# A change to a kernel

A Trainium2 kernel in Tile. Each change is traced through the code before it is run; then its result is given, and at the end why.

## The inputs

From the reference program:

~~~python
D_MODEL = 1024
BATCH = 1
SEQ = 1024
DEPTH = 1
ATT_HEAD_DIM = 64
D_ATT = D_MODEL // 2
N_ATT_HEADS = D_ATT // ATT_HEAD_DIM
D_CONV = D_MODEL // 2
N_CONV_GROUPS = 8
CONV_WIDTH = 31
Q_BLOCK = 128
LN_EPS = 1e-5
GATE_INIT_STD = 0.02
DEEPNORM_ALPHA = (2 * DEPTH) ** 0.25
DEEPNORM_BETA = (8 * DEPTH) ** -0.25
IN_WIDTHS = (D_ATT, D_ATT, D_ATT, D_ATT, D_CONV, D_CONV, D_CONV, D_MODEL, D_MODEL)
D_IN = sum(IN_WIDTHS)
_first_inputs = first_inputs
_narrow_inputs = first_inputs
DEPTH_2 = 2
NORM_EPS = 1e-5
N_EVEN = (DEPTH_2 + 1) // 2
N_ODD = DEPTH_2 // 2
POOL_WINDOWS = (2, 4, 8, 16)
N_POOL_GROUPS = len(POOL_WINDOWS)
POOL_WIDTH = D_MODEL
POOL_GC = POOL_WIDTH // N_POOL_GROUPS
CONV_WIDTH_2 = D_MODEL
CONV_K = 3
EVEN_WIDTH = POOL_WIDTH + CONV_WIDTH_2
EVEN_IN = POOL_WIDTH + 3 * CONV_WIDTH_2 + EVEN_WIDTH
HEAD_DIM = 64
N_HEADS = D_MODEL // HEAD_DIM
N_KV_HEADS = 2
GROUP = N_HEADS // N_KV_HEADS
ATTN_WIDTH = N_HEADS * HEAD_DIM
WINDOW = 128
CHUNK = 64
def setup_inputs(seed=0):
    out = dict(first_inputs(seed))
    for name, value in second_inputs(seed + 1).items():
        if name != "x":
            out[name + "_2"] = value
    for name, value in third_inputs(seed + 2).items():
        if name != "x":
            out[name + "_3"] = value
    return out
def setup_inputs(seed=0):
    import zlib
    import numpy as np
    out = dict(_drawn_inputs(seed))
    spreads = {}
    factors = {'b_out_odd_2': 8.0, 'conv_b_3': 2.735, 'ple_norm_w_3': 4.041}
    for name, (base, spread) in spreads.items():
        noise = np.random.default_rng([zlib.crc32(name.encode()), seed]).standard_normal(out[name].shape)
        drawn = base * np.exp(spread * noise) if base else spread * noise
        out[name] = __import__('jax').numpy.asarray(drawn.astype(out[name].dtype))
    for name, factor in factors.items():
        out[name] = (out[name] * factor).astype(out[name].dtype)
    return out
~~~

## The kernel

This version passes the check below. Parts that the changes do not touch are left out, as marked.

~~~python
import math
from contextlib import ExitStack, contextmanager
import numpy as np
import concourse.bass as bass
import concourse.tile as tile
from concourse import mybir
F32 = mybir.dt.float32
F32R = mybir.dt.float32r
BF16 = mybir.dt.bfloat16
I32 = mybir.dt.int32
AF = mybir.ActivationFunctionType
ALU = mybir.AluOpType
# ... lines 13 to 15 left out
S = 1024
D = 1024
HALF = 512
# ... lines 19 to 27 left out
def halves():
    return ((0, slice(0, HALF)), (1, slice(HALF, S)))
def half(h):
    return slice(h * HALF, (h + 1) * HALF)
# ... lines 32 to 51 left out
class Core:
    def __init__(self, ctx, tc, I):
        self.tc, self.nc, self.I = tc, tc.nc, I
        nc = self.nc
        self.cp = ctx.enter_context(tc.tile_pool(name="consts", bufs=1))
        self.wp = ctx.enter_context(tc.tile_pool(name="weights", bufs=3))
        self.pp = ctx.enter_context(tc.tile_pool(name="psum", bufs=4, space=PSUM))
# ... lines 59 to 64 left out
    def constants(self):
        nc = self.nc
        self.ident = self.const("ident", (128, 128))
        self.ones = self.cp.tile([128, 128], F32, name="ones")
        nc.gpsimd.memset(self.ones, 1.0)
        self.identb = self.cp.tile([128, 128], BF16, name="identb")
        nc.gpsimd.tensor_copy(self.identb, self.ident)
    def n(self, base):
        self.uid += 1
        return f"{base}_{self.uid}"
    @contextmanager
    def pool(self, name, bufs=1, side=None):
# ... lines 77 to 80 left out
    def const(self, name, shape, dt=F32, pool=None):
        t = (pool or self.cp).tile(list(shape), dt, name=name)
        self.nc.sync.dma_start(t, self.I[name])
        return t
    def mm_bank(self):
        return self.pp.tile([128, HALF], F32, tag="mm", name=self.n("mm"), bufs=3)
    def aux_bank(self):
        return self.pp.tile([128, HALF], F32, tag="aux", name=self.n("aux"), bufs=2)
# ... lines 89 to 102 left out
        ps = self.mm_bank()
        for i in range(n):
            nc.tensor.matmul(ps[:, 0:128], a, a, start=i == 0, stop=i == n - 1)
    def split_into(self, src, hi, lo, eng=None):
        self.nc.scalar.copy(hi, src)
        (eng or self.nc.gpsimd).tensor_sub(lo, src, hi.bitcast(F32))
    def mm3(self, ps, w, x, half, first=True, last=True, cols=slice(None)):
        hi, lo = w
        n, total = 0, 3 * x.n
        for k in range(x.n):
            xh, xl = x.at(k, half)
            for a, b in ((hi, xh), (hi, xl), (lo, xh)):
                ins = self.nc.tensor.matmul(ps, a[:, k, :], b[:, cols], start=first and n == 0, stop=last and n == total - 1).ins
                if self.pin is not None:
                    self.after(ins, self.pin)
                    self.pin = None
                n += 1
            if self.hooks and k in (x.n // 2 - 1, x.n - 1):
                self.mark = ins
# ... lines 122 to 124 left out
    def dense(self, srcs, x, evac, group=1):
        self.dense_list([(src, lambda hf, ps, i=i: evac(i, hf, ps)) for i, src in enumerate(srcs)], x, group)
    def dense_list(self, items, x, group=1):
        load = lambda its: [self.weight(src, x.n, 128) for src, _ in its]
        for g in range(0, len(items), group):
# ... lines 130 to 136 left out
            for h in range(2):
                for w, (_, evac) in zip(loaded, its):
                    self.one(w, x, h, evac)
    def dense_half(self, srcs, x, evac, h, cols=slice(0, HALF), eng=None):
        for i, src in enumerate(srcs):
            self.one(self.weight(src, x.n, 128, eng), x, h, lambda hf, ps, i=i: evac(i, ps), cols)
    def one(self, w, x, h, evac, cols=slice(0, HALF)):
        ps = self.mm_bank()[:, 0:cols.stop - cols.start]
        self.mm3(ps, w, x, h, cols=cols)
        evac(h, ps)
        self.tick()
    def tick(self):
        for _ in range(min(self.rate, len(self.bg))):
# ... lines 150 to 153 left out
    def tables(self, name):
        pre = self.nc.scalar.preload_act_table_set(name).ins
        for i in self.users:
            self.after(pre, i)
        self.pre, self.users = pre, []
    def after(self, ins, first):
        self.tc.add_manual_dep(ins, first.name, mybir.DependencyInfo(mybir.DependencyClass.NoSync, mybir.DependencyReason.DATA), reason="tables")
    def act(self, out, in_, func, **kw):
        ins = self.nc.scalar.activation(out, in_, func, **kw).ins
        if self.pre is not None:
            self.after(ins, self.pre)
        self.users.append(ins)
    def in_turn(self, ins):
        if self.mark is not None:
            self.after(ins.ins, self.mark)
            self.turned = ins.ins
    def rsqrt(self, pool, v, n):
# ... lines 171 to 177 left out
        for _ in range(3):
            a, z = t(), t()
            nc.vector.scalar_tensor_tensor(a, y, -0.5, y, op0=ALU.mult, op1=ALU.mult)
            nc.vector.tensor_mul(a, a, v)
            nc.vector.scalar_tensor_tensor(z, a, 1.5, y, op0=ALU.add, op1=ALU.mult)
            y = z
        return y
    def exp(self, pool, x):
        nc, shape = self.nc, list(x.shape)
        n, t = (pool.tile(shape, F32, name=self.n("exp")) for _ in range(2))
        b = pool.tile(shape, I32, name=self.n("expb"))
        ts = nc.vector.tensor_scalar
        ts(n, x, 1.0 / math.log(2.0), 1000.0, op0=ALU.mult, op1=ALU.min)
        ts(n, n, -1000.0, ROUND, op0=ALU.max, op1=ALU.add)
        nc.vector.tensor_scalar_add(n, n, -ROUND)
        for c in LN2:
            nc.vector.scalar_tensor_tensor(x, n, -c, x, op0=ALU.mult, op1=ALU.add)
        ts(x, x, 1.0, -1.0, op0=ALU.min, op1=ALU.max)
        self.act(t, x, AF.Tanh, scale=0.5)
        ts(x, t, -1.0, 1.0, op0=ALU.mult, op1=ALU.add)
        nc.vector.reciprocal(x, x)
        nc.vector.scalar_tensor_tensor(x, t, 1.0, x, op0=ALU.add, op1=ALU.mult)
# ... lines 200 to 205 stand in the diff
    def stat_bank(self):
        self.turn = (self.turn + 1) % len(self.stat_tags)
        tag = self.stat_tags[self.turn]
        return self.aux_bank() if tag == "aux" else self.pp.tile([128, HALF], F32, tag="stat", name=self.n("stat"), bufs=1)
    def col_sums(self, ps, at, accs, n=4):
        for b in range(n):
            for i, acc in enumerate(accs):
                self.in_turn(self.nc.tensor.matmul(ps[:, at + b:at + b + 1], acc[:, b * 128:(b + 1) * 128], self.ones[:, 0:1],
                                                   start=i == 0, stop=i == len(accs) - 1))
    def spread(self, pool, col, tag, n=4, bufs=2):
        ps = self.stat_bank()
        for b in range(n):
            self.in_turn(self.nc.tensor.matmul(ps[:, b * 128:(b + 1) * 128], col[:, b:b + 1].to_broadcast([128, 128]),
                                               self.ident, start=True, stop=True))
        row = pool.tile([128, n * 128], F32, tag=tag, name=self.n(tag), bufs=bufs)
        self.nc.scalar.copy(row, ps[:, :n * 128])
        return row
    def inverse_rms(self, pool, accs, eps, dim, n=4):
        ps = self.stat_bank()
        self.col_sums(ps, 0, accs, n)
        v = pool.tile([128, n], F32, tag=f"rmsv{n}", name=self.n("rmsv"), bufs=2)
        self.nc.vector.tensor_scalar(v, ps[:, 0:n], 1.0 / dim, eps, op0=ALU.mult, op1=ALU.add)
        return self.rsqrt(pool, v, n)
class Squares:
    def __init__(self, K, pool, n=HALF, tag="sq", bufs=2, key=0, engines=None):
        self.engines = engines or (K.nc.vector, K.nc.gpsimd)
        self.K, self.pool, self.n, self.tag, self.bufs, self.key, self.accs, self.count = K, pool, n, tag, bufs, key, [], 0
    def add(self, src, scale=1.0):
        K, nc = self.K, self.K.nc
        T = lambda tag, bufs: self.pool.tile([128, self.n], F32, tag=tag, name=K.n(tag), bufs=bufs)
        i = self.count % 2
        if self.count < 2:
            self.accs.append(T(f"{self.tag}{self.key}{i}", 1))
            nc.scalar.activation(self.accs[i], src, AF.Square, scale=scale)
        else:
            sq = T(self.tag, self.bufs)
# ... lines 242 to 248 left out
    def __init__(self, K, tmp, y, gcol, eps, keys=(0, 1)):
        self.K, self.tmp, self.y, self.gcol, self.eps, self.keys = K, tmp, y, gcol, eps, keys
# ... lines 251 to 258 left out
        K = self.K
        self.row[hf] = K.spread(K.ypools[0], K.inverse_rms(self.tmp, self.acc[hf].total(), self.eps, D), "row")
def block1(K, hold, g0, then):
# ... lines 262 to 265 left out
    K.spill = {}
    K.tables("sigmoid_and_others")
    es1, ex = ExitStack(), ExitStack()
    p1, px = left(es1, "p1"), right(ex, "px")
    x = Act(K, 8, "x", (px, px))
    bin_ = p1.tile([128, 44], F32, name="b_in")
    with K.pool("pr") as pr:
        K.warm(37)
        K.first = [K.weight_tiles(8, 128) for _ in range(2)]
        def weight(i, ks):
            raw, hi, lo = (t[:, ks] for t in K.first[i])
            nc.sync.dma_start(raw, w_in[(20, 16)[i]][:, ks])
            K.split_into(raw, hi, lo, nc.vector)
        def put(ks, hf):
            for k in ks:
                raw = pr.tile([128, HALF], F32, name=f"xraw{k}{hf}")
                nc.sync.dma_start(raw, I["xT"][k][:, half(hf)])
                x.put(k, hf, raw, nc.vector)
        a, b = slice(0, 4), slice(4, 8)
        weight(0, a)
        put([0], 0)
        weight(1, a)
        put([1, 2, 3], 0)
        weight(0, b)
        weight(1, b)
        put(range(4, 8), 0)
# ... lines 292 to 301 stand in the diff
        K.stat_tags = "stat",
        cz, az = attention1(K, pb, bin_, x, v, mask)
    es1.close()
    K.stat_tags = "stat", "aux"
    el = ExitStack()
    if True:
        pl = left(el, "pl")
        lng, lnb = K.const("ln_g", (128, 8), pool=pl), K.const("ln_b", (128, 8), pool=pl)
        with ExitStack() as em:
            pm = left(em, "pm")
            m = Act(K, 8, "m", (pm, pm))
            with K.pool("pz") as pz:
                merge(K, pm, pz, m, cz, az)
            ex.close()
            hp = right(hold, "h")
            h = [hp.tile([128, S], F32, name=f"h{e}") for e in range(8)]
            K.ypools = [right(hold, "ya"), None]
            n0 = Norm(K, pl, K.activation(), g0, 1e-5, keys=(0, 0))
            ln = [LayerNorm(K, pl, D, 1e-5, bufs=4, engines=e) for e in (None, (nc.vector, nc.vector))]
            w_out = [I["w_out"][e] for e in range(8)]
            cross = {}
# ... lines 323 to 348 left out
            def finish(hf, engines=None):
                t = [a[:, half(hf)] for a in h]
                sg, rows = Squares(K, pl, bufs=4, key="g", engines=engines), []
# ... lines 352 to 354 left out
                def factors():
# ... lines 356 to 359 left out
                    T = lambda: pl.tile([128, 4], F32, tag="rmsv", name=K.n("rmsv"), bufs=5)
                    v, q, u = T(), T(), T()
# ... lines 362 to 367 left out
                    rows.extend([r, K.rsqrt(pl, u, 4)])
                def scale():
                    r = K.spread(pl, rows[0], "lnrow", bufs=1)
# ... lines 371 to 375 left out
                def row():
                    n0.row[hf] = K.spread(K.ypools[0], rows[1], "row")
# ... lines 378 to 383 left out
        K.ypools[1] = right(hold, "yb")
        center, factors, scale, row = finish(1, (nc.vector, nc.vector))
        K.hooks, K.pinned = [center] + wait(5) + [factors] + wait(1) + [scale] + wait(2) + [row], True
        more = then(h, n0)
        K.pinned = False
        el.close()
    return h, n0, more
class LayerNorm:
    def __init__(self, K, pool, dim, eps, n=HALF, bufs=2, engines=None):
        self.engines = engines
        self.K, self.pool, self.dim, self.eps, self.n, self.bufs, self.count = K, pool, dim, eps, n, bufs, 0
    def add(self, t, eng=None):
        K, nc = self.K, self.K.nc
# ... lines 397 to 405 left out
    def center(self, t, more=None):
        K, nc = self.K, self.K.nc
        row = K.stat_bank()[:, :self.n]
        K.in_turn(nc.tensor.matmul(row, K.ones, self.s, start=True, stop=True))
        self.sq = Squares(K, self.pool, self.n, "sq", self.bufs, engines=self.engines)
        for e, a in enumerate(t):
# ... lines 412 to 419 left out
def spilled(K, name, j, hs, t):
    if (name, j) not in K.spill:
        K.spill[name, j] = K.dp.tile([128, S], F32, name=K.n("sp_" + name))
    K.nc.sync.dma_start(K.spill[name, j][:, hs], t)
def projections(K, pa, bin_, x, v):
    nc, I = K.nc, K.I
    w_in = I["w_in"]
    cw = K.const("conv_w", (128, 4, 31), pool=pa)
    cb = K.const("conv_b", (128, 4), pool=pa)
    bv = K.const("b_v", (128, 512), pool=pa)
    items = []
    def conv_tile(j):
        sb = pa.tile([128, S], F32, tag="sig", name=K.n("sig"), bufs=3)
        cpad = pa.tile([128, 30 + S], F32, tag="cpad", name=K.n("cpad"), bufs=4)
        nc.gpsimd.memset(cpad[:, :30], 0.0)
        o = pa.tile([128, S], F32, tag="co", name=K.n("co"), bufs=2)
        def evb(hf, ps):
            K.act(sb[:, half(hf)], ps, AF.Sigmoid, bias=bin_[:, 20 + j:21 + j])
        def eva(hf, ps):
            nc.vector.scalar_tensor_tensor(cpad[:, 30 + hf * HALF:30 + (hf + 1) * HALF], ps, bin_[:, 16 + j:17 + j],
                                           sb[:, half(hf)], op0=ALU.add, op1=ALU.mult)
            if hf == 1:
                K.bg.append(first)
                K.bg.extend(lambda tap=tap: tapped(tap) for tap in range(29, -1, -1))
                K.bg.append(lambda: spilled(K, "conv", j, slice(0, S), o))
        def first():
            nc.vector.tensor_scalar(o, cpad[:, 30:30 + S], cw[:, j, 30:31], cb[:, j:j + 1], op0=ALU.mult, op1=ALU.add)
        def tapped(tap):
            nc.vector.scalar_tensor_tensor(o, cpad[:, tap:tap + S], cw[:, j, tap:tap + 1], o, op0=ALU.mult, op1=ALU.add)
        items.append((w_in[20 + j], evb))
        items.append((w_in[16 + j], eva))
    K.rate = 4
    for j in range(4):
        conv_tile(j)
    for hf in range(2):
        ps = [K.mm_bank() for _ in range(2)]
        for k in range(8):
            for (_, wh, wl), p in zip(K.first, ps):
                xh, xl = x.at(k, hf)
                for n, (a, b) in enumerate(((wh, xh), (wh, xl), (wl, xh))):
                    nc.tensor.matmul(p, a[:, k, :], b, start=k + n == 0, stop=k + n == 9)
        for p, (_, evac) in zip(ps, items):
            evac(hf, p)
    K.dense_list(items[2:], x)
    for c in range(2):
        wa, wb = K.weight(I["w_v"][c, 0], 4, 256), K.weight(I["w_v"][c, 1], 4, 256)
        for tb in range(8):
            ps = K.mm_bank()
            n = 0
            for k in range(8):
                wh, wl = (wa, wb)[k // 4]
                xh, xl = x.at(k, tb // 4)
                ts = slice(tb % 4 * 128, (tb % 4 + 1) * 128)
                for a, b in ((xh, wh), (xl, wh), (xh, wl)):
                    nc.tensor.matmul(ps[:, :256], a[:, ts], b[:, k % 4, :], start=n == 0, stop=n == 23)
                    n += 1
            nc.vector.tensor_add(v[:, tb, c * 256:(c + 1) * 256], ps[:, :256], bv[:, c * 256:(c + 1) * 256])
            K.tick()
    def gate(name, col):
        def ev(i, hf, ps):
            t = pa.tile([128, HALF], F32, tag="gt", name=K.n("gt"), bufs=3)
            g = pa.tile([128, HALF], F32, tag="gs", name=K.n("gs"), bufs=2)
# ... lines 482 to 489 left out
def conv_branch(K, pb):
    nc = K.nc
    lg, lb = K.const("conv_ln_g", (128, 4), pool=pb), K.const("conv_ln_b", (128, 4), pool=pb)
    Q = 256
    T = lambda tag, bufs: pb.tile([128, Q], F32, tag=tag, name=K.n(tag), bufs=bufs)
    def stretch(q):
        hs, ln, t = slice(q * Q, (q + 1) * Q), LayerNorm(K, pb, 512, 1e-5, Q, 1), []
        def load():
            for j in range(4):
                t.append(T("lnt", 4))
# ... lines 500 to 504 left out
        def gated(j):
# ... lines 506 to 508 left out
            z, g = T("sq", 1), T("lnsum", 1)
# ... lines 510 to 518 left out
    return [s for q in range(S // Q) for s in stretch(q)]
def attention1(K, pb, bin_, x, v, mask):
    nc, I = K.nc, K.I
    w_in = I["w_in"]
    b8 = pb.tile([128, 4], F32, name="b8")
    nc.vector.tensor_scalar_mul(b8, bin_[:, 0:4], 0.125)
    qk = {}
    def project(name, p):
        hi = pb.tile([128, S], F32R, tag=name + "h", name=K.n(name + "h"), bufs=2)
        lo = pb.tile([128, S], F32R, tag=name + "l", name=K.n(name + "l"), bufs=2)
        qk[name, p] = (hi, lo)
        def ev(_, hf, ps):
            hs = half(hf)
            f = pb.tile([128, HALF], F32, tag="qkf", name=K.n("qkf"), bufs=2)
# ... lines 533 to 538 left out
    def gate(i):
        def ev(_, hf, ps):
            t = pb.tile([128, HALF], F32, tag="gt", name=K.n("gt"), bufs=1)
# ... lines 542 to 546 left out
    K.bg += conv_branch(K, pb)
    late = []
    K.rate = 2
    for p in range(4):
# ... lines 551 to 554 left out
        (qh, ql), (kh, kl) = qk["q", p], qk["k", p]
        for n in range(8):
            tb = n if p < 3 else 7 - n
            with K.tc.high_priority(offset=2000):
                o = attention_step(K, pb, p, tb, qh, ql, kh, kl, v, mask, o if n % 4 else None)
                if n % 4 == 3:
                    hs = half(tb // 4)
                    zt = pb.tile([128, HALF], F32, tag="zt", name=K.n("zt"), bufs=1)
# ... lines 563 to 566 left out
                    else:
                        late.append((tb // 4, zt))
# ... lines 569 to 571 left out
    def gated(c):
        a = Act(K, 4, None, None)
        a.t = {(j, hf): x.t[2 * j + hf, c] for j in range(4) for hf in range(2)}
        return a
    def load(a, name, j, tag):
        t = pb.tile([128, S], F32, tag=tag, name=K.n("ld"), bufs=4)
        nc.sync.dma_start(t, K.spill[name, j])
        for hf in (1, 0):
            a.put(j, hf, t[:, half(hf)], nc.vector)
    cz, az = gated(0), gated(1)
    for j in range(4):
        load(cz, "cz", j, "e")
    for j in range(3):
        load(az, "az", j, "z")
    for hf, t in late:
        az.put(3, hf, t, nc.vector)
    return cz, az
def attention_step(K, pb, p, tb, qh, ql, kh, kl, v, mask, o):
    nc = K.nc
    L = (tb + 1) * 128
# ... lines 592 to 612 stand in the diff
        nc.vector.tensor_tensor(e[:, :L], e[:, :L], z[:, :L], op=ALU.max)
        nc.vector.tensor_tensor_scan(e[:, rev], e[:, rev], e[:, rev], 0.0, op0=ALU.add, op1=ALU.bypass)
        nc.vector.tensor_sub(z[:, :L], z[:, :L], e[:, :L])
        K.act(z[:, :L], z[:, :L], AF.Exp)
        wt = pb.tile([128, 8, 128], F32, tag="wt", name=K.n("wt"), bufs=3)
        for s0 in range(0, tb + 1, 4):
            ns = min(4, tb + 1 - s0)
            pt = K.tp_bank()
            for i in range(ns):
                nc.tensor.transpose(pt[:, i * 128:(i + 1) * 128], z[:, (s0 + i) * 128:(s0 + i + 1) * 128], K.ident)
            src = pt[:, :ns * 128].rearrange("p (a b) -> p a b", b=128)
            if hh == 0:
                nc.scalar.copy(wt[:, s0:s0 + ns, :], src)
            else:
                nc.vector.tensor_copy(wt[:, s0:s0 + ns, :], src)
        wts.append(wt)
    if o is None:
        o = K.mm_bank()
    oc = slice((tb % 4) * 128, (tb % 4) * 128 + 128)
    for sb in range(tb + 1):
        for hh in range(2):
            hd = 2 * p + hh
            nc.tensor.matmul(o[hh * 64:hh * 64 + 64, oc], v[:, sb, hd * 64:hd * 64 + 64], wts[hh][:, sb, :],
                             start=sb == 0, stop=sb == tb)
    return o
def merge(K, pm, pz, m, cz, az):
    nc, I = K.nc, K.I
    K.tables("sigmoid_and_others")
    b2 = K.const("b_conv_proj", (128, 8), pool=pm)
# ... lines 642 to 645 left out
        ps = {}
# ... lines 647 to 663 left out
def even(K, h, norm, pe):
# ... lines 665 to 667 left out
    cw = K.const("conv_w_2", (128, 8, 3), pool=pe)
    psc = K.const("pool_scale_2", (128, 8), pool=pe)
    ic = K.const("pool_count", (128, 4, 16), pool=pe)
    row2, sz, wp, up = {}, {}, {}, {}
    def silu_z(j):
        def ev(hf, ps):
            if hf == 0 and j not in sz:
                sz[j] = pe.tile([128, S], F32, tag="sz", name=K.n("sz"), bufs=2)
# ... lines 676 to 686 left out
    def padded():
        t = pe.tile([128, 16 + S], F32, tag="up", name=K.n("up"), bufs=3)
# ... lines 689 to 696 left out
    def pooled_group(g, pg, m):
        w = 2 << g
        pl = []
        for i in range(2):
# ... lines 701 to 704 left out
            while sh < w:
                n = padded()
                nc.vector.tensor_add(n[:, 16:], s[:, 16:], s[:, 16 - sh:16 + S - sh])
# ... lines 708 to 713 left out
            hi = pg.tile([128, S], F32R, tag="plh", name=K.n("plh"), bufs=2)
            lo = pg.tile([128, S], F32R, tag="pll", name=K.n("pll"), bufs=2)
# ... lines 716 to 735 left out
    def conv_tile(j, m):
        cu = pe.tile([128, 16 + S], F32, tag="up", name=K.n("cu"), bufs=3)
        t = pe.tile([128, 16 + S], F32, tag="up", name=K.n("cv"), bufs=3)
        nc.gpsimd.memset(cu[:, 14:16], 0.0)
        def evc(_, hf, ps):
            nc.vector.tensor_mul(t[:, half(hf)], ps, row2[hf])
        def evh(_, hf, ps):
# ... lines 743 to 748 left out
        def evb(_, hf, ps):
# ... lines 750 to 763 left out
    sz[2] = third.enter_context(K.pool("pt", side="right")).tile([128, S], F32, name="sz2")
# ... lines 765 to 791 left out
def rope_tables(K, pool):
    nc, I = K.nc, K.I
    cs = pool.tile([128, S], F32, name="rope_c")
    sn = pool.tile([128, S], F32, name="rope_s")
    f = K.const("rope_freq", (128, 2), pool=pool)
    pi = pool.tile([128, S], I32, name="rope_i")
    nc.sync.dma_start(pi, I["positions_2"].to_broadcast([128, S]))
# ... lines 799 to 808 left out
    K.act(cs, cs, AF.Sin, scale=0.5)
# ... lines 810 to 812 left out
class Odd:
    def __init__(self, K, h, norm, po, pq, rope):
        nc = K.nc
        self.K, self.h, self.norm, self.po, self.pq, self.rope = K, h, norm, po, pq, rope
        self.bo = K.const("b_in_odd_2", (128, 18), pool=po)
        self.sink = K.const("attn_sinks_2", (128, 8, 2), pool=po)
# ... lines 819 to 821 left out
        self.mask = po.tile([128, 4, 256], BF16, name="swmask")
        m32 = K.const("sw_mask", (128, 256), pool=pq)
        for i in range(4):
            nc.vector.tensor_copy(self.mask[:, i, :], m32)
        nc.vector.memset(self.mask[:, 0, 0:128], NEG)
# ... lines 827 to 830 left out
        self.K.nc.scalar.activation(f, f, AF.Identity, scale=scale, bias=b)
        return f
    def gate(self, j):
        K, nc = self.K, self.K.nc
        def ev(hf, ps):
            if hf == 0:
                self.z[j] = self.po.tile([128, S], F32, tag="z", name=K.n("z"), bufs=2)
# ... lines 838 to 844 left out
    def rotated(self, col, scale, b, tag, bufs, out, key):
        K, nc = self.K, self.K.nc
        swap = [i ^ 8 if i < 16 else i for i in range(32)]
        cs, sn = self.rope
        def ev(hf, ps):
            hs = half(hf)
            if hf == 0:
                out[key] = tuple(self.po.tile([128, S], F32R, tag=tag + c, name=K.n(tag + c), bufs=bufs) for c in "hl")
# ... lines 853 to 856 left out
            nc.vector.tensor_mul(f, f, cs[:, hs])
            nc.vector.tensor_add(f, f, sw)
            K.split_into(f, out[key][0][:, hs], out[key][1][:, hs])
        return K.I["w_in_odd_2"][col], ev
    def query(self, j):
        return self.rotated(j, 0.125, self.b8[:, j:j + 1], "q", 2, self.q, j)
    def values(self):
        K, nc = self.K, self.K.nc
        self.v = self.po.tile([128, 8, 128], F32, name="v_t")
        def ev(hf, ps):
            f = self.linear(ps, hf, 1.0, self.bo[:, 9:10])
            pt = K.tp_bank()
            for i in range(4):
                nc.tensor.transpose(pt[:, i * 128:(i + 1) * 128], f[:, i * 128:(i + 1) * 128], K.ident)
            nc.scalar.copy(self.v[:, 4 * hf:4 * hf + 4, :], pt.rearrange("p (a b) -> p a b", b=128))
        return K.I["w_in_odd_2"][9], ev
    def inputs(self):
        keys = self.rotated(8, 1.0, self.bo[:, 8:9], "k", 1, self.q, "k")
        self.K.dense_list([keys, self.values(), self.query(0), self.gate(0)], self.norm.y, group=4)
    def step(self, j, t0, o):
# ... lines 877 to 894 stand in the diff
            nc.vector.tensor_tensor(m[:, 0:2], m[:, 0:2], sk, op=ALU.max)
            nc.vector.tensor_scalar_mul(m[:, 2:4], m[:, 0:2], -1.0)
            nc.vector.tensor_sub(m[:, 4:6], sk, m[:, 0:2])
            K.act(m[:, 4:6], m[:, 4:6], AF.Exp)
            p = po.tile([128, 2, 256], F32, tag="p", name=K.n("p"), bufs=3)
            for i in range(2):
                K.act(p[:, i, :], sc[:, i, :], AF.Exp, bias=m[:, 2 + i:3 + i], accum_out=m[:, 6 + i:7 + i])
            nc.vector.tensor_add(m[:, 6:8], m[:, 6:8], m[:, 4:6])
            nc.vector.reciprocal(m[:, 6:8], m[:, 6:8])
            for i in range(2):
                nc.vector.tensor_scalar_mul(p[:, i, :], p[:, i, :], m[:, 6 + i:7 + i])
            pt = K.tp_bank()
            for i in range(2):
                for b in range(2):
                    if t0 + i + b > 0:
                        c = (2 * i + b) * 128
                        nc.tensor.transpose(pt[:, c:c + 128], p[:, i, b * 128:(b + 1) * 128], K.ident)
            w = po.tile([128, 4, 128], F32, tag="pt", name=K.n("pt"), bufs=4)
            c = 1 if t0 == 0 else 0
            src = pt[:, c * 128:].rearrange("p (a b) -> p a b", b=128)
            if hh:
                nc.scalar.copy(w[:, c:, :], src)
# ... lines 917 to 919 left out
        for i in range(2):
            tb = t0 + i
            bs = [b for b in range(2) if tb - 1 + b >= 0]
            for b in bs:
                for hh in range(2):
                    nc.tensor.matmul(o[hh * 64:hh * 64 + 64, tb % 4 * 128:(tb % 4 + 1) * 128],
                                     self.v[:, tb - 1 + b, hh * 64:hh * 64 + 64], ws[hh][:, 2 * i + b, :], start=b == bs[0], stop=b == 1)
    def pair(self, j, beside):
        K, nc = self.K, self.K.nc
        self.om[j] = K.dp.tile([128, S], F32, name=K.n("sp_om"))
        for tb in range(0, 8, 2):
            with K.tc.high_priority(offset=2000):
                if tb % 4 == 0:
                    o = K.mm_bank()
                self.step(j, tb, o)
            if tb // 2 in beside:
                beside[tb // 2]()
            if tb % 4 == 2:
                with K.tc.high_priority(offset=2000):
                    z = self.z[j][:, half(tb // 4)]
                    nc.vector.tensor_mul(z, o, z)
                    nc.sync.dma_start(self.om[j][:, half(tb // 4)], z)
def odd(K, h, norm, gf, g3):
    nc, I = K.nc, K.I
    y = norm.y
    with K.pool("po") as po:
# ... lines 946 to 958 left out
        with K.pool("tn2") as tn:
            n2 = Norm2(K, tn, None, gf, g3, 1e-5, 1e-6)
            bo = K.const("b_out_odd_2", (128, 8), pool=tn)
# ... lines 962 to 971 left out
            def out(hf, es):
                K.dense_half([w[e] for e in es], m, lambda i, ps: ev(es[i], hf, ps), hf)
# ... lines 974 to 989 left out
class Norm2(Norm):
# ... lines 991 to 993 left out
        super().__init__(K, tmp, y, g12, eps1, keys=(0, 0))
# ... lines 995 to 1002 left out
    def finish(self, hf, h):
        K, nc, tmp = self.K, self.K.nc, self.tmp
        ps = K.stat_bank()
# ... lines 1006 to 1022 left out
        else:
            for step in self.store(h, hf, tmp, r1):
                step()
    def store(self, h, hf, pool, r1):
        K, nc = self.K, self.K.nc
        row1 = K.spread(pool, r1, "row1", bufs=1)
        def step(k):
            if hf == 0:
                self.x[k] = K.dp.tile([128, S], F32, name=K.n("sp_x"))
# ... lines 1032 to 1034 left out
        return [lambda k=k: step(k) for k in range(8)]
# ... lines 1036 to 1048 left out
SB = 2
class S5:
    def __init__(self, K):
        self.K = K
        dram = lambda name, shape: K.dp.tile(list(shape), F32, name=name)
        self.uD, self.yD, self.kD = dram("s5uD", (8, 128, S)), dram("s5yD", (64, 16, 8, 128)), dram("s5kD", (64, 16, 256))
        self.gD, self.hD = dram("s5gD", (8, 128, 4, 2, 128)), dram("s5hD", (8, 128, 4, 2, 128))
        self.tD = dram("s5tD", (2, 128, 2, 2, 32))
    def matrices(self, pool):
        K, nc = self.K, self.K.nc
# ... lines 1059 to 1064 left out
        steps = [clear]
        for hb in range(2):
            steps += self.powers(pool, hb)
            for sb in range(16 // SB):
                steps += self.batch(pool, hb, sb)
        return steps
    def powers(self, pool, hb):
        K, nc, I = self.K, self.K.nc, self.K.I
        P, V = 16, nc.vector
        pairs = slice(hb * P, (hb + 1) * P)
# ... lines 1075 to 1082 left out
        def begin():
            tp = t["pool"] = tmp.enter_context(K.pool("s5t"))
            steps = K.const("s5_steps", (128, 8), pool=tp).unsqueeze(1).to_broadcast(sh)
            dt = load(tp, "log_dt", (128, P))
            K.exp(tp, dt)
            for src, dst in (("a_re", "re"), ("a_im", "im")):
# ... lines 1089 to 1091 left out
                V.tensor_tensor(part(tp, dst + "8", sh), y.unsqueeze(2).to_broadcast(sh), steps, op=ALU.mult)
# ... lines 1093 to 1110 left out
        def power():
# ... lines 1112 to 1123 left out
            for n, (r, i) in enumerate(((r8, i8), (r16, i16))):
                T = part(tp, f"turn{n}", (128, 2, 2, P))
                for k in range(2):
                    V.tensor_copy(T[:, k, k], r)
                V.tensor_copy(T[:, 0, 1], i)
                V.tensor_scalar_mul(T[:, 1, 0], i, -1.0)
                for k in range(2):
                    nc.sync.dma_start(self.tD[n][:, k, :, pairs], T[:, k])
# ... lines 1132 to 1149 left out
        def fetch(*names):
            r = [pool.tile([128, P, 16], F32, tag=f"s5in{i}", name=K.n("s5in"), bufs=1) for i in range(2)]
            for x, n in zip(r, names):
# ... lines 1153 to 1167 left out
    def cmul(self, pool, out_r, out_i, x, p, neg):
        (xr, xi), (pr, pi), eng = x, p, self.K.nc.gpsimd
        T = lambda: pool.tile([128, SB, 9, 16], F32, tag="cmul", name=self.K.n("cmul"), bufs=1)[:, :, :out_r.shape[2], :]
        t = T()
# ... lines 1172 to 1174 left out
        t = T()
# ... lines 1176 to 1181 left out
    def batch(self, pool, hb, sb):
        K, nc = self.K, self.K.nc
        ps_, p0 = slice(sb * SB, (sb + 1) * SB), hb * 16 + sb * SB
        at = (p0 // 4, slice(None), slice(p0 % 4, p0 % 4 + SB))
# ... lines 1186 to 1188 left out
        def inject():
# ... lines 1190 to 1197 left out
            nc.scalar.copy(gt, pt.rearrange("p (a c b) -> p a c b", c=2, b=128))
# ... lines 1199 to 1204 left out
        def taps():
            bd = pool.tile([128, SB, 2, 32], F32, tag="s5bd", name=K.n("s5bd"), bufs=1)
            nc.gpsimd.memset(bd, 0.0)
            for par in range(2):
                r = slice(par * 64, par * 64 + 64)
                for c in range(2):
                    nc.gpsimd.tensor_copy(bd[r, :, c, par * 16:par * 16 + 16], self.b[c][r, ps_, :])
            kt = K.aux_bank()
# ... lines 1213 to 1217 left out
            nc.scalar.copy(ks, kt[0:SB * 32, 0:128])
            nc.sync.dma_start(self.kz[p0 * 32:(p0 + SB) * 32, 128:256], ks)
        return [inject, outputs, taps]
    def inject(self, X, U, pool, bt):
        K, nc = self.K, self.K.nc
        g = pool.tile([128, 4, 2, 128], F32, tag="s5g", name=K.n("s5g"), bufs=2)
        nc.sync.dma_start(g, self.gD[bt])
        for c in range(2):
            x = K.score_bank()
# ... lines 1227 to 1231 left out
            if c:
                nc.scalar.copy(dst, src)
# ... lines 1234 to 1236 left out
    def carry(self, X, bt, c0):
        nc, ps_ = self.K.nc, slice(bt * 4, bt * 4 + 4)
        n = (126 - c0) // 2 + 1
        sh = (128, 2, 4, n)
        for s in range(2):
            t = self.tmp.tile([128, HALF], F32, tag="th", name=self.K.n("s5ca"), bufs=2)
            t = t[:, 0:8 * n].rearrange("p (a b c) -> p a b c", a=2, b=4)
            x = X[:, s, ps_, c0 - 1:126:2].unsqueeze(1).to_broadcast(sh)
            f = self.turn[:, s, :, ps_].unsqueeze(3).to_broadcast(sh)
            nc.vector.tensor_tensor(t, x, f, op=ALU.mult)
            o = X[:, :, ps_, c0:127:2]
            nc.vector.tensor_add(o, o, t)
    def recur(self, X, pool):
        nc, sh = self.K.nc, (128, 2, 2, 32)
        def step(c):
# ... lines 1252 to 1255 left out
        return [lambda c=c: step(c) for c in range(3, 127, 2)]
    def outputs(self, X, U, pool, bt):
        K, nc = self.K, self.K.nc
# ... lines 1259 to 1261 left out
        L = pool.tile([128, 8, 128], F32, tag="s5L", name=K.n("s5L"), bufs=2)
        for j in range(8):
            src = self.kD[bt * 8:bt * 8 + 8, :, 128 - 16 * j:256 - 16 * j].rearrange("g h c -> h g c")
            (nc.sync, nc.scalar)[j % 2].dma_start(L[j * 16:j * 16 + 16], src)
        Y = pool.tile([128, 8, 128], F32, tag="s5Y", name=K.n("s5Y"), bufs=2)
        ys = [K.score_bank(), K.score_bank()]
        at = lambda par, i, c0: ys[par][:, i * 128 + c0:(i + 1) * 128]
        for i in range(4):
            for par in range(2):
                nc.tensor.matmul(at(par, i, 0), L[:, 2 * i + par, :], U(8 * bt + 2 * i + par), start=i == 0, stop=False)
        for i in range(4):
            for c in range(2):
                for par in range(2):
                    r = slice(par * 64, par * 64 + 64)
                    nc.tensor.matmul(at(par, i, 1), h[r, i, c, :], X[r, c, bt * 4 + i, 0:127], start=False, stop=i == 3 and c == 1)
        for par in range(2):
            dst = Y.rearrange("p (a b) c -> p a b c", b=2)[:, :, par, :]
            src = ys[par].rearrange("p (a b) -> p a b", b=128)
            if par:
                nc.scalar.copy(dst, src)
# ... lines 1282 to 1286 left out
class SSD:
    def __init__(self, K, norm, store, pd, pc):
        self.K, self.norm, self.store, self.pd, self.pc = K, norm, store, pd, pc
        self.mixd, self.groups = {}, {}
    def constants(self):
        K, nc, pd = self.K, self.K.nc, self.pd
        self.tri, self.after = K.const("tri", (128, 128), pool=pd), K.const("after", (128, 128), pool=pd)
        self.after1 = pd.tile([128, 128], F32R, name="after1")
        nc.scalar.copy(self.after1, self.after)
        self.cw, self.cb = K.const("conv_w_3", (128, 16, 4), pool=pd), K.const("conv_b_3", (128, 16), pool=pd)
        nc.gpsimd.tensor_scalar_mul(self.cw, self.cw, 0.5)
        nc.gpsimd.tensor_scalar_mul(self.cb, self.cb, 0.5)
        self.Dh, self.nw = K.const("ssd_D_3", (128, 16), pool=pd), K.const("ssd_norm_w_3", (128, 8), pool=pd)
# ... lines 1300 to 1302 left out
    def times(self, tp):
        K, nc, I, pool = self.K, self.K.nc, self.K.I, self.pd
# ... lines 1305 to 1310 left out
        b, al = K.const("dt_bias_3", (128, 16), pool=tp), K.const("A_log_3", (128, 16), pool=tp)
        bc = lambda x: x.unsqueeze(1).to_broadcast((128, 8, 16))
        x, e, s, q, p = (tp.tile(sh, F32, name=K.n("sp")) for _ in range(5))
# ... lines 1314 to 1318 left out
        def steps():
# ... lines 1320 to 1340 left out
        def decays():
            r = []
            for name, m in (("ecs", self.tri), ("dec", self.after), ("tot", K.ones)):
                ps = K.aux_bank()
# ... lines 1345 to 1349 left out
        return [lambda: product(0), lambda: product(1), steps, lambda: None, lambda: None, decays]
    def conv_in(self, g, i):
        K, nc, pool, cw = self.K, self.K.nc, self.pc, self.cw
# ... lines 1353 to 1355 left out
        def ev(_, hf, ps):
# ... lines 1357 to 1371 left out
    def to_time(self, src, dst, at):
        K, nc = self.K, self.K.nc
        for b in range(2):
# ... lines 1375 to 1380 left out
            if b:
                nc.scalar.copy(o, i)
            else:
                nc.vector.tensor_copy(o, i)
    def rest(self, g, pool):
        K, nc, y = self.K, self.K.nc, self.norm.y
        sz = pool.tile([128, 8, 256], F32, tag="szt", name=K.n("szt"), bufs=2)
        wz = [K.weight(K.I["w_z_3"][g, i], 4, 256) for i in range(2)]
        for tb in range(8):
            ps = K.mm_bank()
            n = 0
            for k in range(8):
                wh, wl = wz[k // 4]
                xh, xl = y.at(k, tb // 4)
                ts = slice(tb % 4 * 128, (tb % 4 + 1) * 128)
                for p, q in ((xh, wh), (xl, wh), (xh, wl)):
                    nc.tensor.matmul(ps[:, :256], p[:, ts], q[:, k % 4, :], start=n == 0, stop=n == 23)
                    n += 1
            z = sz[:, tb, :]
            nc.scalar.activation(z, ps[:, :256], AF.Copy, scale=self.zc[:, tb:tb + 1])
# ... lines 1401 to 1415 left out
    def scan(self, g, pool):
        K, nc = self.K, self.K.nc
        t, xt, bt, sz = self.groups[g]
        CT, BT = t[3], t[2]
        hs = slice(4 * g, 4 * g + 4)
# ... lines 1421 to 1424 left out
        for c in range(8):
            cs = slice(c * 128, (c + 1) * 128)
            ps = K.aux_bank()
            for n, a in enumerate(self.ap):
# ... lines 1429 to 1453 left out
            if c < 7:
                xw = pool.tile([128, 256], F32, tag="xw", name=K.n("xw"), bufs=2)
                nc.gpsimd.tensor_tensor(v64(xw), v64(x), h64(self.dec[:, c, hs]), op=ALU.mult)
                pn = K.aux_bank()
# ... lines 1458 to 1480 left out
        K, sz = self.K, self.groups[g][3]
# ... lines 1482 to 1485 left out
    def leave(self, g, b, i, pool):
        K, nc, e = self.K, self.K.nc, 2 * g + i
        if b == 0:
            self.mixd[e] = K.dp.tile([128, S], F32, name=K.n("sp_mb"))
# ... lines 1490 to 1496 left out
def block3(K, h, norm, s5, out):
# ... lines 1498 to 1502 left out
    dram = lambda name: K.dp.tile([128, S], F32, name=K.n(name))
    zsd, ygd, mad = [{e: dram(n) for e in range(8)} for n in ("sp_zs", "sp_yg", "sp_ma")]
    U = lambda g: h[g // 8][:, g % 8 * 128:(g % 8 + 1) * 128]
    with K.pool("sd") as pd, K.pool("sc") as pc:
# ... lines 1507 to 1518 left out
        with K.pool("s5") as ps5:
# ... lines 1520 to 1554 left out
            with K.pool("s5z") as pz, K.pool("sdt") as tp:
# ... lines 1556 to 1559 left out
                z = lambda es, hf: K.dense_half([win[8 + e] for e in es], y, lambda i, ps: evz(es[i], hf, ps), hf)
# ... lines 1561 to 1569 left out
        with K.pool("ssd") as p:
            ssd.rest(0, p)
            Dc = K.const("s5_D_3", (128, 8), pool=pd)
# ... lines 1573 to 1598 left out
    last(K, h, norm, ssd.mixd, mb, mad, out)
def glu(K, ssd, p, pc, store, ygd, zsd, mad):
    nc, I = K.nc, K.I
    bg = K.const("s5_b_glu_3", (128, 8), pool=K.cp)
# ... lines 1603 to 1618 left out
        K.act(t, ps, AF.Tanh, scale=0.5, bias=bg[:, e:e + 1])
# ... lines 1620 to 1624 left out
    for hf in range(2):
        K.dense_half([I["w_glu_3"][e] for e in range(8)], yg, lambda e, ps: ev(e, hf, ps), hf)
        if hf == 0:
            for e, t in enumerate(early):
                nc.sync.dma_start(t, ssd.mixd[e][:, half(0)])
            K.bg += [lambda e=e, t=t: mb.put(e, 0, t, nc.vector) for e, t in enumerate(early)]
# ... lines 1631 to 1635 left out
def last(K, h, norm, mixd, mb, mad, out):
    nc, I = K.nc, K.I
    gp, gf = K.const("ple_norm_w_3", (128, 8), pool=K.cp), K.const("final_norm_w_3", (128, 8), pool=K.cp)
    K.tables("sigmoid_and_others")
    with K.pool("la") as pl:
        for e in range(8):
            nc.sync.dma_start(h[e], norm.x[e])
        T = lambda n, bufs: pl.tile([128, HALF], F32, tag=n, name=K.n(n), bufs=bufs)
        pa = Act(K, 2, "pa", (pl, pl))
        def load(src, put):
            t = T("ld", 4)
# ... lines 1647 to 1659 left out
        for hf in range(2):
# ... lines 1661 to 1666 left out
            for k in range(2):
                load(I["pT_3"][k][:, half(hf)], lambda t: pa.put(k, hf, t, nc.vector))
        acc, wp = {}, {}
        def ple(e, hf, ps):
            t = T("pg", 2)
# ... lines 1672 to 1678 left out
            K.mm3(pp, (wh[:, i:i + 2, :], wl[:, i:i + 2, :]), pa, hf)
# ... lines 1680 to 1698 left out
def cols(v):
    return np.ascontiguousarray(np.asarray(v).reshape(-1, 128).T)
def rep(v):
    return np.ascontiguousarray(np.broadcast_to(np.asarray(v).reshape(1, -1), (128, np.asarray(v).size)))
def host1(a):
    w = np.asarray(a["w_in"])[0]
    r = {}
    r["xT"] = np.ascontiguousarray(np.asarray(a["x"])[0].T.reshape(8, 128, 1024))
# ... lines 1707 to 1718 left out
    r["att_mask"] = np.where(s < t, 0.0, -1e30).astype(np.float32)
    r["ident"] = np.eye(128, dtype=np.float32)
    return r
def host2(a):
# ... lines 1723 to 1737 left out
    r["attn_sinks_2"] = np.ascontiguousarray(rep(g("attn_sinks_2")[0].reshape(2, 8).T).reshape(128, 8, 2))
# ... lines 1739 to 1754 left out
def host3(a):
# ... lines 1756 to 1783 left out
    r["pT_3"] = np.ascontiguousarray(np.asarray(a["p_3"])[0, 0].T.reshape(2, 128, 1024))
    i, j = np.arange(128)[:, None], np.arange(128)[None]
    r["tri"] = (i <= j).astype(np.float32)
    r["after"] = (i > j).astype(np.float32)
    return r
def program(nc, tc, I, out):
    with ExitStack() as es:
        K = Core(es, tc, I)
# ... lines 1792 to 1797 left out
        h, n0, more = block1(K, es, g0, then)
        g1 = K.const("norm_g_2_1", (128, 8))
        gf, g3 = K.const("final_norm_g_2", (128, 8)), K.const("norm_w_3", (128, 8))
# ... lines 1801 to 1803 left out
def kernel(**inputs):
# ... lines 1805 to 1811 left out
    out = nc.dram_tensor("out", (D, S), F32, kind="ExternalOutput").ap()
# ... lines 1813 to 1815 left out
    return np.ascontiguousarray(r.results[0]["out"].T).reshape(1, S, D)
~~~

## The check

Each version is built for the chip and then run in the instruction-level simulator with its race detector on. The run must end, and the outputs must be finite and agree with the reference within bounds. A version can fail by a data race, a semaphore race, a deadlock, NaN or inf, wrong values, a read of memory that it has not written, or a refusal by the build. The simulator fills memory that was never written with NaN and refuses most reads of bytes that still belong to an earlier tile. Tile gives a tile its slot at its first write; tiles of one tag take their slots in the order in which the code first writes them, while other ready work may be reordered; a deadlock over slots is found when the kernel is built.

## Change 1, to the kernel above

~~~diff
--- before.py
+++ after.py
@@ -200,6 +200,13 @@
         ts(n, n, -127.0, 127.0, op0=ALU.max, op1=ALU.min)
         ts(b, n, 127.0, 8388608.0, op0=ALU.add, op1=ALU.mult)
         nc.vector.tensor_mul(x, x, b.bitcast(F32))
+    def in_order(self, *steps):
+        last = None
+        for step in steps:
+            ins = step.ins
+            if last is not None:
+                self.after(ins, last)
+            last = ins
     def score_bank(self):
         self.turn = (self.turn + 1) % 3
         return self.pp.tile([128, HALF], F32, tag="stat", name=self.n("stat"), bufs=1) if self.turn == 2 else self.aux_bank()
@@ -292,10 +299,9 @@
         nc.gpsimd.dma_start(bin_, I["b_in"])
         put(range(8), 1)
     K.constants()
-    mask = p1.tile([128, 128], BF16, name="attmaskb")
+    mask = K.const("att_mask", (128, 128), pool=p1)
     v = p1.tile([128, 8, 512], F32, name="v")
     with K.pool("pa") as pa:
-        nc.gpsimd.tensor_copy(mask, K.const("att_mask", (128, 128), pool=pa))
         projections(K, pa, bin_, x, v)
     with K.pool("pb") as pb:
         K.tables("natural_log_exp_and_others")
@@ -592,21 +598,20 @@
     ts = slice(tb * 128, (tb + 1) * 128)
     rev = slice(L - 1, None, -1)
     wts = []
-    for hh in range(2):
-        rows = slice(hh * 64, hh * 64 + 64)
-        z = pb.tile([128, S], F32, tag="z", name=K.n("z"), bufs=4)
-        e = pb.tile([128, S], F32, tag="e", name=K.n("e"), bufs=4)
-        nch = 1 if L <= 512 else 2
-        step = (L // 128 + nch - 1) // nch * 128
-        for c0 in range(0, L, step):
-            n = min(step, L - c0)
-            ps = K.aux_bank()
-            diag = c0 + n == L
-            for i, (a, b) in enumerate(((qh, kh), (qh, kl), (ql, kh))):
-                nc.tensor.matmul(ps[:, :n], a[rows, ts], b[rows, c0:c0 + n], start=i == 0, stop=i == 2 and not diag)
-            if diag:
-                nc.tensor.matmul(ps[:, n - 128:n], K.identb, mask, start=False, stop=True)
-            nc.scalar.copy(z[:, c0:c0 + n], ps[:, :n])
+    T = lambda tag: [pb.tile([128, S], F32, tag=tag, name=K.n(tag), bufs=4) for _ in range(2)]
+    zs, es = T("z"), T("e")
+    rows = [slice(hh * 64, hh * 64 + 64) for hh in range(2)]
+    nch = 1 if L <= 512 else 2
+    step = (L // 128 + nch - 1) // nch * 128
+    for c0 in range(0, L, step):
+        n = min(step, L - c0)
+        ps = [K.aux_bank() for _ in range(2)]
+        K.in_order(*(nc.tensor.matmul(o[:, :n], a[r, ts], b[r, c0:c0 + n], start=i == 0, stop=i == 2)
+                     for i, (a, b) in enumerate(((qh, kh), (qh, kl), (ql, kh))) for o, r in zip(ps, rows)))
+        for z, bank in zip(zs, ps):
+            nc.scalar.copy(z[:, c0:c0 + n], bank[:, :n])
+    for hh, (z, e) in enumerate(zip(zs, es)):
+        nc.gpsimd.tensor_add(z[:, L - 128:L], z[:, L - 128:L], mask)
         nc.vector.tensor_scalar_min(e[:, :L], z[:, :L], 40.0)
         K.act(e[:, :L], e[:, :L], AF.Exp)
         K.act(e[:, :L], e[:, :L], AF.Ln, bias=1.0)
@@ -877,18 +882,15 @@
         K, nc, po, mask = self.K, self.K.nc, self.po, self.mask
         (qh, ql), (kh, kl) = self.q[j], self.q["k"]
         ws = []
-        for hh in range(2):
-            r = slice(hh * 64, hh * 64 + 64)
-            ps = K.score_bank()
-            sc = ps.rearrange("p (a b) -> p a b", a=2)
-            nc.tensor.matmul(ps, K.identb, mask[:, 0:2, :] if t0 == 0 else mask[:, 2:4, :], start=True, stop=False)
-            for i in range(2):
-                tb = t0 + i
-                k0 = max(tb - 1, 0)
-                c = 256 - (tb + 1 - k0) * 128
-                for n, (a, b) in enumerate(((qh, kh), (qh, kl), (ql, kh))):
-                    nc.tensor.matmul(sc[:, i, c:], a[r, tb * 128:(tb + 1) * 128], b[r, k0 * 128:(tb + 1) * 128],
-                                     start=False, stop=i == 1 and n == 2)
+        rows = [slice(hh * 64, hh * 64 + 64) for hh in range(2)]
+        ps = [K.score_bank() for _ in range(2)]
+        scs = [o.rearrange("p (a b) -> p a b", a=2) for o in ps]
+        K.in_order(*([nc.tensor.matmul(o, K.identb, mask[:, 0:2, :] if t0 == 0 else mask[:, 2:4, :], start=True, stop=False) for o in ps]
+                     + [nc.tensor.matmul(sc[:, i, 256 - (tb + 1 - k0) * 128:], a[r, tb * 128:(tb + 1) * 128], b[r, k0 * 128:(tb + 1) * 128],
+                                         start=False, stop=i == 1 and n == 2)
+                        for i, tb, k0 in ((i, t0 + i, max(t0 + i - 1, 0)) for i in range(2))
+                        for n, (a, b) in enumerate(((qh, kh), (qh, kl), (ql, kh))) for sc, r in zip(scs, rows)]))
+        for hh, sc in enumerate(scs):
             sk = self.sink[:, j, hh:hh + 1].to_broadcast([128, 2])
             m = po.tile([128, 8], F32, tag="m", name=K.n("m"), bufs=6)
             nc.vector.tensor_reduce(m[:, 0:2], sc, axis=AX.X, op=ALU.max)
~~~

### Trace

1. Hunks in order.
- `in_order` is added to `Core`: it chains `.ins` objects through `self.after`.
- `mask` becomes an F32 `K.const("att_mask", ...)` in `p1`, replacing a BF16 tile in `p1` plus an F32 staging tile in `pa`. The GpSimd cast goes away.
- `attention_step`: both heads' `z` and `e` tiles (tags "z" and "e", bufs 4) are made up front. Each chunk takes two aux banks (bufs 2) and alternates matmuls on rows 0-63 and 64-127. The mask matmul is replaced by a GpSimd add in SBUF.
- `Odd.step`: two score banks at once, mask matmuls first, then alternating heads. The softmax loop follows.

2. Names and scopes. In `attention_step`, the parameter `o` is the accumulator that `if o is None` tests later. The new `for o, r in zip(ps, rows)` sits inside a generator expression, so its `o` stays local. `Odd.step` reuses `o` in `for o in ps` inside a list comprehension, which is local too, and the later `matmul(o[hh * 64...` uses the parameter. `hh` is still defined by `for hh, (z, e)` and by `for hh, sc in enumerate(scs)`. Lines 917 to 919 are left out; the printed code around them uses `w`, `c`, `src` and `hh`, all still defined.

3. `in_order`. The star unpacks all matmuls first, so they are traced in code order, and then edges are added later-on-earlier. `step.ins` matches `.ins` taken from a matmul in `mm3`. `self.after(ins, last)` passes an instruction object and uses `last.name`, as `after` expects. Scheduling happens at context exit, so an edge added a few instructions late still counts. Every edge points forward on one engine, so the edges alone form no cycle. `SSD` has its own attribute `after`, but `in_order` runs on `Core`.

4. The mask load. `const` writes the F32 tile by a sync DMA from `I["att_mask"]`, which the host builds as float32, and Tile orders the GpSimd reader after that DMA. No dtype cast is involved, which matters because only the GpSimd path may cast. `p1` lives until `es1.close()`, after `attention1`, so the bytes remain owned while read. Space: 128*4 = 512 bytes against 256, so `p1` grows by 256 bytes per partition while `pb` is open. In the `pa` phase the total falls by 256. The `pb` total cannot be formed from the printed lines, and this growth is small.

5. Chunk arithmetic.
- tb=0: L=128, nch=1, step=128, one chunk with n=128.
- tb=4: L=640, nch=2, step=(5+1)//2*128=384, chunks 0:384 and 384:640.
- tb=7: L=1024, step=512, two chunks of 512, which is exactly one bank of fp32.

In each case the copies fill `z[:, 0:L]` before the add on `z[:, L-128:L]`. That add and `tensor_scalar_min(e[:, :L], z[:, :L], 40.0)` therefore read only written columns. For tb=4 the added range 512:640 lies in the second chunk.

6. Does the accumulation still close properly? Each bank receives three matmuls, i=0 with `start`, i=2 with `stop`. The interleaved groups use `ps[0]` and `ps[1]`, two tiles live at once, hence different banks. The Trainium skill's PSUM page says that `first_mm` clears bits only in the output's bank, so neither start disturbs the other group. The old `stop=i == 2 and not diag` becomes `stop=i == 2`, consistent with the removed fourth matmul.

7. Row tiles. The two heads occupy different row groups and can overlap in the array. The PSUM page makes two row tiles writing one bank and quadrant a collision. Here rows 0-63 go to `ps[0]` and rows 64-127 to `ps[1]`. Across chunks a physical slot can pass from head 1 to head 0, but the new tile is written only after the old one's release, which depends on its ScalarE copy and thereby on its last matmul. No unordered pair remains.

8. Slot cycles in attention. Aux has bufs=2 and each chunk needs both. Slots are taken at first write: `ps[0]` by the first matmul, `ps[1]` by the second. Each release needs only its ScalarE copy, which depends on no aux tile of a later chunk. Background conv work calls `stat_bank`, and `K.stat_tags = "stat",` keeps it off aux. For "z" and "e", a step has two live tiles each of four slots. The first writes are z0, z1, then e0, e1; releases come from transposes and subtractions of the same step. `wt` has bufs 3 and still takes two per step in the same order. The later `load` tiles come after all steps. This closes without a cycle.

9. Mask arithmetic and legality. `nc.gpsimd.tensor_add` has z, z and mask, all F32 and all SBUF, so the bar on GpSimd touching PSUM is respected. Orientation: the removed matmul with the identity gave out = mask, with query on partitions and key on columns, and the add uses the same layout. A masked entry becomes about -1e30: min keeps it, Exp gives 0, Ln(0+1) gives 0, the max with z gives 0, z minus the scan stays about -1e30, and the last Exp gives 0. Row t=0 of tb=0 is fully masked and gives zero weights with no division. No inf arises. The add is in place between engines, so its order with the ScalarE copy, the VectorE min and the later max comes from tile tracking.

10. `Odd.step` banks. `score_bank` moves `turn` modulo 3 and returns stat when turn is 2. Starting from turn 0 a pair is (aux, stat), from 1 it is (stat, aux), from 2 it is (aux, aux). Could both be stat, with its single slot? Consecutive turns cannot both be 2, so no. Intervening `stat_bank` calls set turn to 0 or 1 but never occur between the two calls of a pair. Two of their users, `spread` and `inverse_rms`, hold one bank until an evacuation that needs no second bank, so they add no hold-and-wait across tags.

11. `Odd.step` indices. For t0=0, i=0: tb=0, k0=0, start column 256-128=128, width 128. For i=1: tb=1, k0=0, column 0, width 256. For t0=6, i=1: tb=7, k0=6, column 0, k range 768:1024. These equal the old `c`. The mask matmul with `start=True` writes all 512 columns of its own bank, so later `start=False` writes accumulate on set bits. Chain order is mask o0, mask o1, then alternating heads; `stop` falls on i=1, n=2 for each. The full-row mask write and the half-row writes to one bank also depend on each other through the tile. Reads by `tensor_reduce` and Exp follow.

12. Weighing. No fault was found. The riskiest new access is the pair of concurrent row-tile groups, closed by `ps = [K.aux_bank() for _ in range(2)]` giving each head its own bank. Second is the GpSimd add on `z`, closed by its range lying in the last copied chunk. What remains is the unseen SBUF total against 256 extra bytes and the builder's handling of the manual edges. The forecast is a pass.

Verdict before the run: it passes the check (chance of passing: 88 in 100).

### Result

The version passed the check. It also gave the right result on a Trainium2 chip.

## Why change 1 passed

A near version read memory that it had not written, or went out of bounds:

~~~text
RuntimeError: Attempt to read data for psum tensor aux_852_5418 (id: 277) accessed memory that's potentially conflicting with
  - aux_806_5130 (line 88, 
~~~

From that version to this one:

~~~diff
--- before.py
+++ after.py
@@ -609,6 +609,6 @@
         K.in_order(*(nc.tensor.matmul(o[:, :n], a[r, ts], b[r, c0:c0 + n], start=i == 0, stop=i == 2)
                      for i, (a, b) in enumerate(((qh, kh), (qh, kl), (ql, kh))) for o, r in zip(ps, rows)))
-        for z, o in zip(zs, ps):
-            nc.scalar.copy(z[:, c0:c0 + n], o[:, :n])
+        for z, bank in zip(zs, ps):
+            nc.scalar.copy(z[:, c0:c0 + n], bank[:, :n])
     for hh, (z, e) in enumerate(zip(zs, es)):
         nc.gpsimd.tensor_add(z[:, L - 128:L], z[:, L - 128:L], mask)
~~~

The easy break is the name `o`. In `attention_step` the parameter `o` carries the head-output bank across four steps, and later `if o is None` decides whether `K.mm_bank()` is called. The new copy loop is a plain `for`, whose targets persist in the function. It holds because it reads `for z, bank in zip(zs, ps):`. The other `o`, in `for o, r in zip(ps, rows)`, stays local to its generator.

The near version wrote `for z, o in zip(zs, ps):`. By Python's scoping rule, `o` then names the last score bank, so no "mm" bank is taken, the value matmuls write into an aux tile, and the function returns it. The message fits: the tile being read is `aux_852_5418`, and its bytes conflict with `aux_806`.

The message does not show the reading instruction. Likely it is the evacuation after `n % 4 == 3`, whose lines are left out. With `tb = 7 - n` at p=3, n=3 gives tb=4, where the last chunk writes 256 columns and `oc` is 0:128. Columns 256 to 511 would still belong to an earlier tile.

The score banks are safe separately: each head has its own, and each is released after its ScalarE copy.

The trace in hindsight. The forecast was right. Step 2 decided it in part: it asked whether `o` is rebound and closed the generator and the comprehension correctly. It did not cite the copy loop, a plain `for` where rebinding would leak, and step 12 ranked the paired banks as the riskiest access instead. The run settles the doubts left in step 12: the unseen space total with 256 more bytes, and the manual edges. Step 2 also leaned lightly on left-out lines in `Odd.step`.

To carry over. When a rewrite adds loops to a function that carries a PSUM tile in a parameter, list each plain `for` target against the names read afterwards; comprehension and generator targets do not leak, plain loop targets do.
